# A change to a kernel

A Trainium2 kernel in Tile. Each change is traced through the code before it is run; then its result is given, and at the end why.

## The reference

~~~python
import math
import jax, jax.numpy as jnp
from jax import lax
import numpy as np
D_MODEL = 1024
BATCH = 1
SEQ = 256
DEPTH = 2
N_HEADS = 4
HEAD_DIM = 64
V_DIM = 2 * HEAD_DIM
ATTN_QK = N_HEADS * 2 * HEAD_DIM
ATTN_V = N_HEADS * V_DIM
ROPE_THETA = 10000.0
Q_BLOCK = 128
CONV_CH = 512
CONV_K = 31
CONV_PAD = (CONV_K - 1) // 2
IN_SPLITS = (ATTN_QK, 2 * ATTN_QK, 2 * ATTN_QK + ATTN_V,
             2 * ATTN_QK + ATTN_V + 2 * CONV_CH)
IN_COLS = 2 * ATTN_QK + ATTN_V + 2 * CONV_CH + 2 * D_MODEL
D_FF = 2816
N_EXPERTS = 8
TOP_K = 2
D_EXPERT = 3584
N_DENSE = (DEPTH + 1) // 2
N_MOE = DEPTH // 2
PLE_DIM = 256
EPS = 1e-6
kernel_name = "hybrid_diffattn_conformer_moe_encoder"
def rms_norm(x, g):
    xf = x.astype(jnp.float32)
    y = xf * lax.rsqrt(jnp.mean(xf * xf, axis=-1, keepdims=True) + EPS)
    return (y * g.astype(jnp.float32)).astype(x.dtype)
def layer_norm(x, g, b):
    xf = x.astype(jnp.float32)
    mu = jnp.mean(xf, axis=-1, keepdims=True)
    xc = xf - mu
    y = xc * lax.rsqrt(jnp.mean(xc * xc, axis=-1, keepdims=True) + EPS)
    return (y * g.astype(jnp.float32) + b.astype(jnp.float32)).astype(x.dtype)
def rope_tables(seq, dtype):
    inv_freq = ROPE_THETA ** (-jnp.arange(0, HEAD_DIM, 2, dtype=jnp.float32) / HEAD_DIM)
    ang = jnp.arange(seq, dtype=jnp.float32)[:, None] * inv_freq[None, :]
    return jnp.cos(ang).astype(dtype), jnp.sin(ang).astype(dtype)
def apply_rope(t, cos, sin):
    t1, t2 = jnp.split(t, 2, axis=-1)
    c = cos[:, None, None, :]
    s = sin[:, None, None, :]
    return jnp.concatenate([t1 * c - t2 * s, t2 * c + t1 * s], axis=-1)
def diff_attention(q, k, v, lam):
    b, s = q.shape[0], q.shape[1]
    nb = s // Q_BLOCK
    qb = q.reshape(b, nb, Q_BLOCK, N_HEADS, 2, HEAD_DIM).transpose(1, 0, 2, 3, 4, 5)
    scale = HEAD_DIM ** -0.5
    def one_block(qi):
        sc = jnp.einsum('bqhcd,bkhcd->bhcqk', qi, k).astype(jnp.float32) * scale
        pr = jax.nn.softmax(sc, axis=-1)
        a = pr[:, :, 0] - lam * pr[:, :, 1]
        return jnp.einsum('bhqk,bkhe->bqhe', a.astype(v.dtype), v)
    o = lax.map(one_block, qb)
    return o.transpose(1, 0, 2, 3, 4).reshape(b, s, N_HEADS, V_DIM)
def conformer_conv(u, conv_w, conv_b, ln_g, ln_b, w_out):
    a, g = jnp.split(u, 2, axis=-1)
    z = a * jax.nn.sigmoid(g)
    z = lax.conv_general_dilated(
        z, conv_w[:, None, :], window_strides=(1,), padding=[(CONV_PAD, CONV_PAD)],
        dimension_numbers=('NWC', 'WIO', 'NWC'), feature_group_count=CONV_CH) + conv_b
    z = jax.nn.silu(layer_norm(z, ln_g, ln_b))
    return z @ w_out
def swiglu(h, w_gu, w_down):
    g, u = jnp.split(h @ w_gu, 2, axis=-1)
    return (jax.nn.silu(g) * u) @ w_down
def moe_swiglu(h, w_router, b_router, we_gu, we_down):
    b, s, d = h.shape
    t = h.reshape(b * s, d)
    logits = (t @ w_router).astype(jnp.float32) + b_router.astype(jnp.float32)
    top_v, top_i = lax.top_k(logits, TOP_K)
    top_w = jax.nn.softmax(top_v, axis=-1)
    combine = jnp.sum(jax.nn.one_hot(top_i, N_EXPERTS, dtype=jnp.float32) * top_w[..., None], axis=1)
    combine = combine.astype(h.dtype)
    out = jnp.zeros_like(t)
    for e in range(N_EXPERTS):
        out = out + combine[:, e:e + 1] * swiglu(t, we_gu[e], we_down[e])
    return out.reshape(b, s, d)
def setup_inputs(seed: int = 0) -> dict:
    key = jax.random.key(seed)
    ks = iter(jax.random.split(key, 40))
    def w(shape, fan_in):
        return jax.random.normal(next(ks), shape, jnp.float32) * (fan_in ** -0.5)
    def gain(shape):
        return 1.0 + 0.02 * jax.random.normal(next(ks), shape, jnp.float32)
    def bias(shape, scale=0.02):
        return scale * jax.random.normal(next(ks), shape, jnp.float32)
    return {
        "x": jax.random.normal(next(ks), (BATCH, SEQ, D_MODEL), jnp.float32),
        "p": jax.random.normal(next(ks), (DEPTH, BATCH, SEQ, PLE_DIM), jnp.float32),
        "g_mix": gain((DEPTH, D_MODEL)),
        "w_in": w((DEPTH, D_MODEL, IN_COLS), D_MODEL),
        "lam": 0.1 * jax.random.normal(next(ks), (DEPTH, 4, HEAD_DIM), jnp.float32),
        "g_subln": gain((DEPTH, V_DIM)),
        "w_attn_out": w((DEPTH, ATTN_V, D_MODEL), ATTN_V),
        "conv_w": w((DEPTH, CONV_K, CONV_CH), CONV_K),
        "conv_b": bias((DEPTH, CONV_CH)),
        "conv_ln_g": gain((DEPTH, CONV_CH)),
        "conv_ln_b": bias((DEPTH, CONV_CH)),
        "w_conv_out": w((DEPTH, CONV_CH, D_MODEL), CONV_CH),
        "w_o": w((DEPTH, D_MODEL, D_MODEL), D_MODEL),
        "g_ffn": gain((DEPTH, D_MODEL)),
        "w_ff_gu": w((N_DENSE, D_MODEL, 2 * D_FF), D_MODEL),
        "w_ff_down": w((N_DENSE, D_FF, D_MODEL), D_FF),
        "w_router": w((N_MOE, D_MODEL, N_EXPERTS), D_MODEL),
        "b_router": bias((N_MOE, N_EXPERTS), 0.01),
        "we_gu": w((N_MOE, N_EXPERTS, D_MODEL, 2 * D_EXPERT), D_MODEL),
        "we_down": w((N_MOE, N_EXPERTS, D_EXPERT, D_MODEL), D_EXPERT),
        "g_ple": gain((DEPTH, D_MODEL)),
        "w_ple_gate": w((DEPTH, D_MODEL, D_MODEL), D_MODEL),
        "w_ple_proj": w((DEPTH, PLE_DIM, D_MODEL), PLE_DIM),
        "g_final": gain((D_MODEL,)),
    }
def reference(x, p, g_mix, w_in, lam, g_subln, w_attn_out, conv_w, conv_b, conv_ln_g,
              conv_ln_b, w_conv_out, w_o, g_ffn, w_ff_gu, w_ff_down, w_router, b_router,
              we_gu, we_down, g_ple, w_ple_gate, w_ple_proj, g_final):
    b, s, _ = x.shape
    cos, sin = rope_tables(s, x.dtype)
    for i in range(DEPTH):
        h = rms_norm(x, g_mix[i])
        q, k, v, u, gl = jnp.split(h @ w_in[i], IN_SPLITS, axis=-1)
        q = apply_rope(q.reshape(b, s, N_HEADS, 2, HEAD_DIM), cos, sin)
        k = apply_rope(k.reshape(b, s, N_HEADS, 2, HEAD_DIM), cos, sin)
        v = v.reshape(b, s, N_HEADS, V_DIM)
        lam_init = 0.8 - 0.6 * math.exp(-0.3 * i)
        lf = lam[i].astype(jnp.float32)
        lam_full = (jnp.exp(jnp.sum(lf[0] * lf[1])) - jnp.exp(jnp.sum(lf[2] * lf[3]))
                    + lam_init)
        o = diff_attention(q, k, v, lam_full)
        o = rms_norm(o, g_subln[i]) * (1.0 - lam_init)
        attn_d = o.reshape(b, s, ATTN_V) @ w_attn_out[i]
        conv_d = conformer_conv(u, conv_w[i], conv_b[i], conv_ln_g[i], conv_ln_b[i],
                                w_conv_out[i])
        ga, gc = jnp.split(gl, 2, axis=-1)
        x = x + (jax.nn.sigmoid(ga) * attn_d + jax.nn.sigmoid(gc) * conv_d) @ w_o[i]
        h = rms_norm(x, g_ffn[i])
        if i % 2 == 0:
            x = x + swiglu(h, w_ff_gu[i // 2], w_ff_down[i // 2])
        else:
            m = i // 2
            x = x + moe_swiglu(h, w_router[m], b_router[m], we_gu[m], we_down[m])
        h = rms_norm(x, g_ple[i])
        x = x + jax.nn.sigmoid(h @ w_ple_gate[i]) * (p[i] @ w_ple_proj[i])
    return rms_norm(x, g_final)
_drawn_inputs = setup_inputs
def setup_inputs(seed=0):
    import zlib
    import numpy as np
    out = dict(_drawn_inputs(seed))
    spreads = {}
    factors = {'g_subln': 12.343,
     'conv_ln_g': 5.968,
     'conv_ln_b': 13.487,
     'b_router': 39.6,
     'g_ple': 54.07,
     'g_final': 8.339,
     'g_ffn': 4.422}
    for name, (base, spread) in spreads.items():
        noise = np.random.default_rng([zlib.crc32(name.encode()), seed]).standard_normal(out[name].shape)
        drawn = base * np.exp(spread * noise) if base else spread * noise
        out[name] = __import__('jax').numpy.asarray(drawn.astype(out[name].dtype))
    for name, factor in factors.items():
        out[name] = (out[name] * factor).astype(out[name].dtype)
    return out
~~~

## The kernel

This version passes the check below. Parts that the changes do not touch are left out, as marked.

~~~python
import math
from contextlib import ExitStack
import numpy as np
import concourse.bass as bass
import concourse.tile as tile
from concourse import mybir
from concourse._compat import with_exitstack
F32 = mybir.dt.float32
F32R = mybir.dt.float32r
BF16 = mybir.dt.bfloat16
I32 = mybir.dt.int32
AF = mybir.ActivationFunctionType
ALU = mybir.AluOpType
AX = mybir.AxisListType
P = 128
SEQ = 256
NT = SEQ // P
D = 1024
KD = D // P
NH = 4
DFF = 2816
NE = 8
DE = 3584
PLE = 256
# ... lines 25 to 31 stand in the diff
    def __getitem__(self, idx):
        return Split(self.hi[idx], self.lo[idx])
@with_exitstack
def encoder_kernel(ctx: ExitStack, tc: tile.TileContext, A: dict, out: bass.AP):
    nc = tc.nc
    const = ctx.enter_context(tc.tile_pool(name="const", bufs=1))
    stat = ctx.enter_context(tc.tile_pool(name="stat", bufs=2))
    acts = ctx.enter_context(tc.tile_pool(name="acts", bufs=1))
# ... lines 40 to 45 stand in the diff
    def bank():
        return psum["mm"].tile([P, 512], F32, tag="mm", name="mm")
    def trbank():
        return psum["tr"].tile([P, 512], F32, tag="tr", name="tr") if psum["tr"] else bank()
    x = const.tile([P, NT, D], F32, name="x")
    x_in = A["x"][0].rearrange("(t p) c -> p t c", p=P)
    nc.sync.dma_start(x[:, :, 0:512], x_in[:, :, 0:512])
    ident = const.tile([P, P], F32, name="ident")
    nc.scalar.dma_start(ident, A["c_ident"])
    setup_mem = acts.tile([P, KD * 2 * SEQ], F32, tag="hTa", name="setup")
# ... lines 56 to 87 left out
    iota = const.tile([P, 2, P], F32, name="iota")
# ... lines 89 to 107 left out
        pt = trbank()
# ... lines 109 to 111 left out
        for src, dst in ((vecs, gcols), (cwr[0], cw[0]), (cwr[1], cw[1])):
# ... lines 113 to 133 left out
    def transposes(srcs, pt):
        for i, v in enumerate(srcs):
            nc.tensor.transpose(pt[:, i * P:(i + 1) * P], v, ident)
    class Rows:
        def __init__(self, src, gname, gk0, tag):
            self.src, self.gname, self.gk0 = src, gname, gk0
            self.tag, self.h = tag, None
            self.ss = None
        def T(self, kp):
# ... lines 143 to 148 left out
            if self.gname is None:
                hi, lo = self.h[:, 2 * kp:2 * kp + 2, 0, :], self.h[:, 2 * kp:2 * kp + 2, 1, :]
# ... lines 151 to 153 left out
            for k in range(2):
                kt = 2 * kp + k
                g, hi = col(self.gname, self.gk0 + kt), self.h[:, kt, 0, :]
# ... lines 157 to 163 left out
        def squares(self, half):
# ... lines 165 to 168 left out
            for t in range(NT):
                scr = acts.tile([P, 512], BF16, tag="scr", name="scr")
                nc.scalar.activation(scr, self.src[:, t, half * 512:(half + 1) * 512], AF.Square,
                                     accum_out=self.ss[:, t, half:half + 1])
            if half == 1:
                s = stat.tile([P, NT], F32, tag="ss1", name="ss1")
                nc.vector.tensor_tensor(s, self.ss[:, :, 0], self.ss[:, :, 1], op=ALU.add)
                self.rstd = rsqrt_mean(s, D, NT)
        def lhs(self, k, t):
            ts = slice(t * P, (t + 1) * P)
            return Split(self.h[:, k, 0, ts], self.h[:, k, 1, ts])
    class Weights:
# ... lines 181 to 187 stand in the diff
            for k in range(0, a, self.step):
                src = raw[:, k:k + self.step, :]
                hi = wsp.tile([P, self.step, b], F32R, tag="wH", name="wH")
                nc.scalar.copy(hi, src)
                lo = wsp.tile([P, self.step, b], F32R, tag="wL", name="wL")
                nc.vector.tensor_tensor(lo, src, hi.bitcast(F32), op=ALU.subtract)
                self.parts.append(Split(hi, lo))
        def at(self, k, cols=slice(None)):
            return self.parts[k // self.step][:, k % self.step, cols]
    def passes(a, b):
        return ((a.hi, b.hi), (a.lo, b.hi), (a.hi, b.lo))
    def panel(lhs, w, nk, width=512, hooks={}, ready=(), block=None):
        ps = [bank() for _ in range(NT)]
        k0, ready = 0, list(ready)
# ... lines 202 to 217 left out
        pt = trbank()
# ... lines 219 to 223 left out
        nc.vector.tensor_tensor(d.lo, v, d.hi.bitcast(F32), op=ALU.subtract)
# ... lines 225 to 227 left out
    def mixer(i, nm, nxt, start=None):
        block = 4 if i == 0 else None
        w_in = kview(A["w_in"][i])
        cols = lambda c0, n=512: w_in[:, :, c0:c0 + n]
        with tc.tile_pool(name=f"mix{i}", bufs=1) as mp:
# ... lines 233 to 235 left out
            oT = mp.tile([P, NH, 2, SEQ], F32R, name="oT")
            gate = [mp.tile([P, NT, D], F32, name=f"gate{b}") for b in range(2)]
            acc = mp.tile([P, 4, SEQ], F32, name="acc")
# ... lines 239 to 242 left out
            def gate_panel(b, half, hooks={}):
                sig_gate(b, half, panel(nm.lhs, cols(2560 + b * D + half * 512), KD, hooks=hooks))
            with tc.tile_pool(name=f"att{i}", bufs=1) as ap, tc.tile_pool(name=f"attw{i}", bufs=2) as aw:
# ... lines 246 to 264 left out
                pg = panel(nm.lhs, cols(2048, 256), KD, 256, {0: start} if start else {})
                glu(0, pa, pg)
                pa = panel(nm.lhs, cols(1792, 256), KD, 256)
                pg = panel(nm.lhs, cols(2304, 256), KD, 256, {4: lambda: glu_T(0)})
# ... lines 269 to 326 left out
                def weights_T():
                    for hp in range(2):
                        pt = trbank()
                        transposes([av[2 * hp + h][:, kt * P:(kt + 1) * P] for h in range(2) for kt in range(NT)], pt)
                        aT = aw.tile([P, 2, NT, P], F32, tag="aT", name="aT")
# ... lines 332 to 334 left out
                def values(t):
                    po = bank()
                    for h in range(NH):
                        for kt in range(NT):
                            nc.tensor.matmul(po[:, h * P:(h + 1) * P], av[h, "T"][:, kt, :],
                                             v[:, kt, h * P:(h + 1) * P], start=kt == 0, stop=kt == NT - 1)
                    ss = stat.tile([P, NH], F32, tag="sso", name="sso")
                    for h in range(NH):
                        scr = aw.tile([P, P], F32, tag="scro", name="scro", bufs=1)
                        nc.scalar.activation(scr, po[:, h * P:(h + 1) * P], AF.Square, accum_out=ss[:, h:h + 1])
                    ro = rsqrt_mean(ss, P, NH)
                    o = aw.tile([P, NH, P], F32, tag="o", name="o", bufs=1)
                    for h in range(NH):
                        nc.scalar.activation(o[:, h, :], po[:, h * P:(h + 1) * P], AF.Copy, scale=ro[:, h:h + 1])
                    av["o"] = o
                def values_T(t):
                    pt = trbank()
                    transposes([av["o"][:, h, :] for h in range(NH)], pt)
                    ptv = pt.rearrange("p (a b) -> p a b", a=NH)
                    hi, lo = oT[:, :, 0, t * P:(t + 1) * P], oT[:, :, 1, t * P:(t + 1) * P]
                    nc.scalar.activation(hi, ptv, AF.Copy, scale=gsub[i])
                    nc.vector.scalar_tensor_tensor(lo, ptv, gsub[i], hi.bitcast(F32), op0=ALU.mult, op1=ALU.subtract)
                scores(0)
                gate_panel(0, 0)
                weights_T()
# ... lines 360 to 369 stand in the diff
                        if k == 0:
                            for c in range(2 * half, 2 * half + 2):
                                nc.vector.tensor_scalar(acc[:, c, :], zT[:, c, k:k + SEQ], wk[c],
                                                        col("conv_b", 4 * i + c), op0=ALU.mult, op1=ALU.add)
                        elif k in ACT_TAPS:
                            pr = mp.tile([P, 2, SEQ], F32, tag="tap", name="tap", bufs=2)
                            for c in range(2):
                                nc.scalar.activation(pr[:, c, :], zT[:, 2 * half + c, k:k + SEQ], AF.Copy,
                                                     scale=wk[2 * half + c])
                            nc.vector.tensor_tensor(acc[:, hs, :], acc[:, hs, :], pr, op=ALU.add)
# ... lines 380 to 397 left out
                def conv_T():
                    for pr in range(2):
                        pt = trbank()
                        transposes([zn[t][:, (2 * pr + c) * P:(2 * pr + c + 1) * P] for c in range(2) for t in range(NT)],
                                   pt)
                        for c in range(2):
                            ch = 2 * pr + c
                            nc.scalar.activation(acc[:, ch, :], pt[:, c * SEQ:(c + 1) * SEQ], AF.Silu,
                                                 scale=col("conv_ln_g", 4 * i + ch), bias=col("conv_ln_b", 4 * i + ch))
                        d, src = cT[:, 2 * pr:2 * pr + 2], acc[:, 2 * pr:2 * pr + 2, :]
                        nc.scalar.copy(d[:, :, 0, :], src)
                        nc.vector.tensor_tensor(d[:, :, 1, :], src, d[:, :, 0, :].bitcast(F32), op=ALU.subtract)
                def branch(b, src, wname, half, hooks={}):
                    w = kview(A[wname][i])
                    ps = panel(lambda k, t: Split(src[:, k, 0, t * P:(t + 1) * P], src[:, k, 1, t * P:(t + 1) * P]),
                               w[:, :, half * 512:(half + 1) * 512], 4, hooks=hooks)
                    for t in range(NT):
                        g, g0 = (gate[j][:, t, half * 512:(half + 1) * 512] for j in (b, 0))
                        nc.vector.tensor_tensor(g, ps[t], g, op=ALU.mult)
# ... lines 417 to 426 stand in the diff
                for half in range(2):
                    hooks = {4: lambda: mT.part(1)} if half == 0 else {6: lambda: nxt.part(0)}
                    ps = panel(mT.lhs, w[:, :, half * 512:(half + 1) * 512], KD, hooks=hooks)
                    for t in range(NT):
                        add_x(t, half, ps[t])
    def ffn(nm, nxt):
        with tc.tile_pool(name="ffn", bufs=1) as fp, tc.tile_pool(name="ffnw", bufs=2) as fw:
            w_gu, w_dn = kview(A["w_ff_gu"][0]), kview(A["w_ff_down"][0])
            nf = DFF // P
            aT = Split(fp.tile([P, nf, SEQ], F32R, name="aTH"), fp.tile([P, nf, SEQ], F32R, name="aTL"))
# ... lines 437 to 441 left out
            for c0 in range(0, DFF, 512):
                w = min(512, DFF - c0)
                pg = panel(nm.lhs, w_gu[:, :, c0:c0 + w], KD, w, {2 if c0 == 0 else 4: flush})
# ... lines 445 to 451 left out
            for half in range(2):
                ps = panel(lambda k, t: aT[:, k, t * P:(t + 1) * P], w_dn[:, :, half * 512:(half + 1) * 512], nf,
                           hooks={4: flush} if half == 0 else {nf - 2: lambda: nxt.part(0)})
                for t in range(NT):
                    add_x(t, half, ps[t])
    class Embedding:
        def __init__(self, i, pool):
            self.i, self.pool = i, pool
            self.pr = pool.tile([P, NT, PLE], F32, name="pr")
            nc.scalar.dma_start(self.pr, A["p"][i, 0].rearrange("(t p) c -> p t c", p=P))
# ... lines 462 to 488 left out
    def route(rp, slots, nm, emb, pp):
# ... lines 490 to 503 left out
        for kt in range(KD):
# ... lines 505 to 507 left out
        pt = trbank()
# ... lines 509 to 517 left out
        for j in range(2):
# ... lines 519 to 530 left out
            if j == 0:
                lg2 = rp.tile([P, NT, NE], F32, name="lg2")
                nc.vector.scalar_tensor_tensor(lg2, o, -3.0e38, lg, op0=ALU.mult, op1=ALU.add)
                lg = lg2
        mask = rp.tile([P, NT, NE], BF16, name="mask")
        nc.vector.tensor_tensor(mask, oh[0], oh[1], op=ALU.add)
        pc = trbank()
        nc.tensor.matmul(pc[:, 0:NE], upp, mask[:, 0, :], start=True, stop=True)
        nc.tensor.matmul(pc[:, NE:2 * NE], ones, mask[:, 0, :], start=True, stop=False)
        nc.tensor.matmul(pc[:, NE:2 * NE], upp, mask[:, 1, :], start=False, stop=True)
        nc.tensor.matmul(pc[:, 2 * NE:3 * NE], ones, mask[:, 0, :], start=True, stop=False)
        nc.tensor.matmul(pc[:, 2 * NE:3 * NE], ones, mask[:, 1, :], start=False, stop=True)
        pos = rp.tile([P, NT, NE], F32, name="pos")
# ... lines 544 to 550 stand in the diff
        ht = acts.tile([P, 2, NT, D], F32R, tag="hTa", name="hTa")
        h = Split(ht[:, 0], ht[:, 1])
        with tc.high_priority(offset=500):
            for t in range(NT):
                hf = rp.tile([P, D], F32, name="hf", bufs=2)
                nc.vector.scalar_tensor_tensor(hf, x[:, t, :], rstd[:, t:t + 1], gB, op0=ALU.mult, op1=ALU.mult)
# ... lines 557 to 563 stand in the diff
        nc.scalar.activation(wts[:, 1, :], dif, AF.Exp)
        nc.vector.tensor_scalar(wts[:, 0, :], wts[:, 1, :], 1.0, None, op0=ALU.add)
        nc.vector.reciprocal(wts[:, 0, :], wts[:, 0, :])
        nc.vector.tensor_tensor(wts[:, 1, :], wts[:, 1, :], wts[:, 0, :], op=ALU.mult)
        cmb = rp.tile([P, NT, NE], F32, name="cmb")
        for j in range(2):
            nc.vector.tensor_tensor(oh[j], oh[j], wts[:, j, :].unsqueeze(2).to_broadcast([P, NT, NE]), op=ALU.mult)
        nc.vector.tensor_tensor(cmb, oh[0], oh[1], op=ALU.add)
        key = rp.tile([P, NE], F32, name="key")
        nc.vector.scalar_tensor_tensor(key, pc[:, 2 * NE:3 * NE], float(NE), iota[:, 0, 0:NE],
# ... lines 574 to 577 left out
        order = rp.tile([P, 8], U32, name="order")
        nc.vector.max_index(order, skey, key)
        ids = acts.tile([P, NE], I32, name="ids")
# ... lines 581 to 590 left out
        rcmb = acts.tile([P, NT, NE], F32, name="rcmb")
        rpos = acts.tile([P, NT, NE], F32, name="rpos")
# ... lines 593 to 606 left out
        rest = acts.tile([P, 2, NE], I32, name="rest")
        nc.vector.tensor_scalar(sov, sov, 0.0, None, op0=ALU.max)
        nc.vector.tensor_copy(rest[:, 0, :], sov)
        oidf = acts.tile([P, NE], F32, name="oidf")
        nc.vector.tensor_copy(oidf, oidx)
        osel = rp.tile([P, NE, NE], F32, name="osel")
        nc.vector.tensor_tensor(osel, iota[:, 0:1, 0:NE].to_broadcast([P, NE, NE]),
                                oidf.unsqueeze(2).to_broadcast([P, NE, NE]), op=ALU.is_equal)
        oexp = rp.tile([P, NE], F32, name="oexp")
# ... lines 616 to 626 stand in the diff
    NJ = DE // 512
    def half_up(e, j, b):
        c0 = b * DE + j * 512
        ps = [bank() for _ in e.tiles]
        for k0 in range(0, KD, 4):
            wt = Weights(e.w_gu[:, k0:k0 + 4, c0:c0 + 512])
            for k in range(4):
                for i, tl in enumerate(e.tiles):
                    pairs = tl.pairs(tl.xe[:, k0 + k, :], wt.at(k))
                    for n, (l, r) in enumerate(pairs):
# ... lines 637 to 639 left out
    def narrow_sum(ps, mw):
        up = mw.tile([P, 256], F32, tag="up", name="up")
        nc.scalar.copy(up[0:64, :], ps[64:128, 0:256])
        nc.scalar.copy(up[64:128, :], ps[0:64, 256:512])
        nc.vector.tensor_tensor(up[0:64, :], ps[0:64, 0:256], up[0:64, :], op=ALU.add)
        nc.vector.tensor_tensor(up[64:128, :], ps[64:128, 256:512], up[64:128, :], op=ALU.add)
        return up
    def silu(e, ps, mw):
        out = []
        for tl, p in zip(e.tiles, ps):
            if tl.wide:
                s = mw.tile([P, 512], F32, tag="s", name="s")
# ... lines 652 to 658 stand in the diff
    def times_up(e, ps, sil, mw):
        for tl, p, s in zip(e.tiles, ps, sil):
            nc.vector.tensor_tensor(s, s, p if tl.wide else narrow_sum(p, mw), op=ALU.mult)
    def act_rows(e, acts_, mw):
# ... lines 663 to 677 stand in the diff
            ats.append(aT)
        return ats
    def down(e, j, ats):
        for tl in e.tiles:
            if j == 0 or tl.acc is not None:
                tl.y = [bank(), bank()]
        first = [j == 0 or tl.acc is not None for tl in e.tiles]
        last = [j == NJ - 1 or tl.acc is not None for tl in e.tiles]
        for kk in range(2):
            wt = Weights(e.w_dn[:, 4 * j + 2 * kk:4 * j + 2 * kk + 2, :])
            for k in range(2):
                f = 2 * kk + k
                for i, tl in enumerate(e.tiles):
                    for half in range(2):
                        pairs = tl.pairs(ats[i][:, f, :], wt.at(k, slice(half * 512, (half + 1) * 512)))
                        for n, (l, r) in enumerate(pairs):
                            nc.tensor.matmul(tl.y[half], l, r, start=(first[i] and f == 0 and n == 0),
                                             stop=(last[i] and f == 3 and n == len(pairs) - 1))
        for tl in e.tiles:
            if tl.acc is not None:
                for half in range(2):
                    d = tl.acc[:, half * 512:(half + 1) * 512]
                    if j == 0:
# ... lines 701 to 757 stand in the diff
        return (A["we_gu"][0, bass.ds(e, 1)].rearrange("o (k p) c -> p (o k) c", p=P),
# ... lines 759 to 836 stand in the diff
            with tc.tile_pool(name=f"rest{u}", bufs=1) as mp, tc.tile_pool(name=f"restw{u}", bufs=2) as mw:
                e = nc.values_load(rest[0:1, 1, u:u + 1], engines=[mybir.EngineType.SP], min_val=0, max_val=NE - 1)
                pick = mp.tile([P, NE], F32, name="pick")
                nc.vector.tensor_scalar(pick, iota[:, 0, 0:NE], oidf[:, u:u + 1], None, op0=ALU.is_equal)
                base = mp.tile([P, 1], F32, name="base")
                nc.vector.tensor_tensor(base, pick[:, 1:2], pick[:, 6:7], op=ALU.subtract)
                nc.vector.tensor_tensor(base, base, pick[:, 7:8], op=ALU.subtract)
                nc.vector.tensor_scalar(base, base, 64.0, float(P), op0=ALU.mult, op1=ALU.add)
                sel = mp.tile([P, NT, 2 * P], F32R, name="sel")
                c = []
                for t in range(NT):
                    pc = mp.tile([P, 2], F32, name="pc", bufs=2)
                    for k, src in enumerate((pos, cmb)):
                        w = mp.tile([P, NE], F32, name="w8", bufs=2)
                        nc.vector.tensor_tensor(w, pick, src[:, t, :], op=ALU.mult)
                        nc.vector.tensor_reduce(pc[:, k:k + 1], w, axis=AX.X, op=ALU.add)
                    nc.vector.tensor_tensor(pc[:, 0:1], pc[:, 0:1], base, op=ALU.subtract)
                    nc.vector.tensor_scalar(sel[:, t, :], iota.rearrange("p a b -> p (a b)"), pc[:, 0:1], None,
# ... lines 855 to 865 stand in the diff
                unit(u)
                if u < 2:
                    units(u + 1)
        units(0)
    order = {mybir.EngineType.PE}
    dense = ExitStack()
    open_psum(dense, mm=6, tr=2)
    psum["hTb"] = dense.enter_context(tc.tile_pool(name="hTb", bufs=1))
    with tc.manual_schedule(engines=order):
# ... lines 875 to 879 left out
        with tc.tile_pool(name="ple0", bufs=1) as pool:
# ... lines 881 to 884 left out
            nm = Rows(x, "g_mix", KD, "hTb")
            pp = pool.tile([P, NT, D], F32, name="pp")
            emb.project(pp, 0, 1)
            ple_rows.part(1)
            ple(0, ple_rows, pp, pool, last_hooks={6: lambda: nm.part(0)})
        moe_rows = Rows(x, "g_ffn", KD, "hTb")
        mixer(1, nm, moe_rows)
# ... lines 892 to 898 stand in the diff
        banks = ExitStack()
        open_psum(banks, mm=8)
        psum["tr"] = None
        moe_main(r, slots)
        experts.close()
    ahead = ExitStack()
    ap = ahead.enter_context(tc.tile_pool(name="ahead", bufs=1, side="right"))
    w_gate, ready = kview(A["w_ple_gate"][1])[:, :, 0:512], []
    for k in range(0, KD, 4):
        ready.append(ap.tile([P, 4, 512], F32, name=f"ahead{k}"))
# ... lines 909 to 932 left out
        ple(1, nm, pp, lp, ready=ready, cuts=(0, 512, 768, D), finished=finished)
# ... lines 934 to 971 left out
~~~

## The check

Each version is built for the chip and then run in the instruction-level simulator with its race detector on. The run must end, and the outputs must be finite and agree with the reference within bounds. A version can fail by a data race, a semaphore race, a deadlock, NaN or inf, wrong values, a read of memory that it has not written, or a refusal by the build. The simulator fills memory that was never written with NaN and refuses most reads of bytes that still belong to an earlier tile. Tile gives a tile its slot at its first write; tiles of one tag take their slots in the order in which the code first writes them, while other ready work may be reordered; a deadlock over slots is found when the kernel is built. The race detector takes semaphore waits and drains, with what follows from them, as order. Queue order serves between TensorE's matmuls and transposes, except in the row-tile case below; on another engine it does not order a compute instruction's write after an earlier compute instruction's read, whatever the distance. It also counts as data races, when nothing orders them, two engines on one PSUM bank and 32-partition quadrant, reads included; two matmuls from different row tiles of one tiling mode into one bank and quadrant; and two Pool instructions in which different Q7 cores both read or both write the same 16 partitions, the cores being counted from each operand's start partition. A wait on an engine's compute instruction covers its earlier compute instructions. Most reads of SBUF or PSUM bytes last written under another tensor's name are refused, padding included.

## Change 1, to the kernel above

~~~diff
--- before.py
+++ after.py
@@ -25,7 +25,7 @@
 CK = 31
 CPAD = 15
 EPS = 1e-6
-ACT_TAPS = range(2, CK, 5)
+ACT_TAPS = range(2, CK, 6)
 class Split:
     def __init__(self, hi, lo):
         self.hi, self.lo = hi, lo
@@ -40,6 +40,7 @@
     wraw = ctx.enter_context(tc.tile_pool(name="wraw", bufs=4))
     wsp = ctx.enter_context(tc.tile_pool(name="wsp", bufs=6))
     psum = {}
+    more_raw = [wraw]
     def open_psum(stack, **bufs):
         for tag, n in bufs.items():
             psum[tag] = stack.enter_context(tc.tile_pool(name=tag, bufs=n, space=bass.MemoryType.PSUM))
@@ -181,7 +182,8 @@
         def __init__(self, ap, raw=None):
             a, b = ap.shape[1], ap.shape[2]
             if raw is None:
-                raw = wraw.tile([P, a, b], F32, tag="raw", name="raw")
+                more_raw.append(more_raw.pop(0))
+                raw = more_raw[-1].tile([P, a, b], F32, tag="raw", name="raw")
                 nc.sync.dma_start(raw, ap)
             self.step = max(1, a // 2)
             self.parts = []
@@ -360,10 +362,9 @@
                 scores(1)
                 gate_panel(0, 1, {4: lambda: values(0)})
                 weights_T()
-                gate_panel(1, 0, {2: lambda: values_T(0), 4: lambda: values(1)})
-                gate_panel(1, 1, {4: lambda: values_T(1)})
+                gate_panel(1, 0, {2: lambda: values(1), 4: lambda: values_T(0), 7: lambda: values_T(1)})
             with tc.tile_pool(name=f"cnv{i}", bufs=1) as cp:
-                for half in range(2):
+                def conv(half):
                     hs = slice(2 * half, 2 * half + 2)
                     for k in range(CK):
                         wk = [cw[i][:, k * 4 + c:k * 4 + c + 1] for c in range(4)]
@@ -417,10 +418,12 @@
                         if b == 1:
                             nc.vector.tensor_tensor(g0, g, g0, op=ALU.add)
                 mT = Rows(gate[0], None, 0, "hTa")
+                conv(0)
+                conv(1)
                 branch(0, oT, "w_attn_out", 0)
+                branch(0, oT, "w_attn_out", 1)
                 conv_norm()
-                branch(0, oT, "w_attn_out", 1)
-                conv_T()
+                gate_panel(1, 1, {5: conv_T})
                 branch(1, cT, "w_conv_out", 0)
                 branch(1, cT, "w_conv_out", 1, {3: lambda: mT.part(0)})
                 w = kview(A["w_o"][i])
@@ -544,7 +547,7 @@
         nc.vector.scalar_tensor_tensor(pos.rearrange("p t e -> p (t e)"), pc[:, 0:2 * NE], 1.0,
                                        mask.rearrange("p t e -> p (t e)"), op0=ALU.add, op1=ALU.mult)
         nc.vector.tensor_scalar(pos, pos, -1.0, None, op0=ALU.add)
-        sel0 = slots.tile([P, NT, 2 * P], F32R, tag="sel0", name="sel0", bufs=1)
+        sel0 = rp.tile([P, NT, 2 * P], F32R, name="sel0")
         for t in range(NT):
             nc.vector.tensor_scalar(sel0[:, t, :], iota.rearrange("p a b -> p (a b)"), pos[:, t, 0:1], None,
                                     op0=ALU.is_equal)
@@ -557,7 +560,7 @@
                 nc.scalar.copy(h.hi[:, t, :], hf)
                 nc.vector.tensor_tensor(h.lo[:, t, :], hf, h.hi[:, t, :].bitcast(F32), op=ALU.subtract)
         first = slots.tile([P, KD, 2, P], F32R, tag="xt", name="xt")
-        gather(h, lambda t: sel0[:, t, :], lambda kt, v: nc.scalar.copy(first[:, kt], v[:, :, 0:P]))
+        run(gather(h, sel0, lambda kt, v: nc.scalar.copy(first[:, kt], v[:, :, 0:P])))
         dif = rp.tile([P, NT], F32, name="dif")
         nc.vector.tensor_tensor(dif, top[1][:, :, 0], top[0][:, :, 0], op=ALU.subtract)
         wts = rp.tile([P, 2, NT], F32, name="wts")
@@ -616,11 +619,11 @@
         nc.vector.tensor_tensor(osel, osel, ordf.unsqueeze(1).to_broadcast([P, NE, NE]), op=ALU.mult)
         nc.vector.tensor_reduce(oexp, osel, axis=AX.X, op=ALU.add)
         nc.vector.tensor_copy(rest[:, 1, :], oexp)
-        return dict(h=h, sel0=sel0, first=first, cmb=rcmb, pos=rpos, ids=ids, rest=rest, oidf=oidf)
+        return dict(h=h, first=first, cmb=rcmb, pos=rpos, ids=ids, rest=rest, oidf=oidf)
     class Tile_:
-        def __init__(self, xe, selT, cmb, acc=None):
+        def __init__(self, xe, pick, cmb, acc=None):
             self.wide = isinstance(xe, Split)
-            self.xe, self.selT, self.cmb, self.acc = xe, selT, cmb, acc
+            self.xe, self.pick, self.cmb, self.acc = xe, pick, cmb, acc
             self.y = None
         def pairs(self, a, w):
             return passes(a, w) if self.wide else ((a, w.hi), (a, w.lo))
@@ -652,7 +655,7 @@
                 nc.scalar.activation(s, p, AF.Silu)
             else:
                 up = narrow_sum(p, mw)
-                s = mw.tile([P, 256], F32, tag="ns", name="ns")
+                s = mw.tile([P, 256], F32, tag="ns", name="ns", bufs=4)
                 nc.scalar.activation(s, up, AF.Silu)
             out.append(s)
         return out
@@ -663,15 +666,14 @@
         ats = []
         for tl, s in zip(e.tiles, acts_):
             if tl.wide:
-                aT = Split(mw.tile([P, 4, P], F32R, tag="aTH", name="aTH"),
-                           mw.tile([P, 4, P], F32R, tag="aTL", name="aTL"))
+                aT = Split(*[mw.tile([P, 4, P], F32R, tag=f"aT{q}", name=f"aT{q}", bufs=3) for q in "HL"])
                 act_T(aT, 0, s, 0, 512)
             else:
                 pt = trbank()
                 for f in range(2):
                     nc.tensor.transpose(pt[:, f * P:(f + 1) * P], s[:, f * P:(f + 1) * P], ident)
                 v = pt[:, :2 * P].rearrange("p (f h c) -> p f h c", f=2, h=2)
-                aT = mw.tile([P, 4, P], F32R, tag="aTn", name="aTn")
+                aT = mw.tile([P, 4, P], F32R, tag="aTn", name="aTn", bufs=3)
                 av = aT.rearrange("p (h f) c -> p f h c", h=2)
                 nc.scalar.copy(av[:, :, :, 0:64], v)
                 nc.vector.tensor_tensor(av[:, :, :, 64:128], v, av[:, :, :, 0:64].bitcast(F32), op=ALU.subtract)
@@ -701,57 +703,82 @@
                         nc.scalar.copy(d, tl.y[half])
                     else:
                         nc.vector.tensor_tensor(d, tl.y[half], d, op=ALU.add)
-    def scatter(tl, mw):
-        selT = tl.selT()
-        for half in range(2):
-            y = tl.y[half] if tl.acc is None else tl.acc[:, half * 512:(half + 1) * 512]
-            ys = Split(mw.tile([P, 512], F32R, tag="yH", name="yH"), mw.tile([P, 512], F32R, tag="yL", name="yL"))
-            nc.scalar.copy(ys.hi, y)
-            nc.vector.tensor_tensor(ys.lo, y, ys.hi.bitcast(F32), op=ALU.subtract)
-            for t in range(NT):
-                po = bank()
-                for j, r in enumerate((ys.hi, ys.lo)):
-                    nc.tensor.matmul(po, selT[:, t * P:(t + 1) * P], r, start=j == 0, stop=j == 1)
-                v = x[:, t, half * 512:(half + 1) * 512]
-                nc.vector.scalar_tensor_tensor(v, po, tl.cmb[t], v, op0=ALU.mult, op1=ALU.add)
+    class Scatter:
+        def __init__(self, tl, mw):
+            self.cmb, self.ys = tl.cmb, []
+            for half in range(2):
+                y = tl.y[half] if tl.acc is None else tl.acc[:, half * 512:(half + 1) * 512]
+                ys = Split(*[mw.tile([P, 4, P], F32R, tag=f"aT{q}", name=f"y{q}", bufs=3).rearrange("p a b -> p (a b)")
+                             for q in "HL"])
+                nc.scalar.copy(ys.hi, y)
+                nc.vector.tensor_tensor(ys.lo, y, ys.hi.bitcast(F32), op=ALU.subtract)
+                self.ys.append(ys)
+            cols = mw.tile([P, NT, P], F32, tag="cols", name="cols", bufs=1)
+            tl.pick(cols)
+            pt = trbank()
+            transposes([cols[:, t, :] for t in range(NT)], pt)
+            self.selT = mw.tile([P, SEQ], F32R, tag="selT", name="selT", bufs=1)
+            nc.vector.tensor_copy(self.selT, pt[:, :SEQ])
+        def add(self):
+            for half, ys in enumerate(self.ys):
+                for t in range(NT):
+                    po = bank()
+                    for j, r in enumerate((ys.hi, ys.lo)):
+                        nc.tensor.matmul(po, self.selT[:, t * P:(t + 1) * P], r, start=j == 0, stop=j == 1)
+                    v = x[:, t, half * 512:(half + 1) * 512]
+                    nc.vector.scalar_tensor_tensor(v, po, self.cmb[t], v, op0=ALU.mult, op1=ALU.add)
     class Expert:
         def __init__(self, weights, tiles):
             self.w_gu, self.w_dn = weights
             self.tiles = tiles
-    def run_chunks(chunks, mw, hooks={}):
-        prev = None
-        def finish(ats):
-            e, j = prev[:2]
-            down(e, j, ats)
-            if j == NJ - 1:
-                for tl in e.tiles:
-                    scatter(tl, mw)
+    def run(steps):
+        for _ in steps:
+            pass
+    def lane(chunks, mw, extra={}):
+        prev, todo, ready, along = None, [], None, iter(())
+        def spare():
+            nonlocal ready
+            if ready:
+                ready.add()
+            ready = Scatter(todo.pop(0), mw) if todo else None
+            next(along, None)
         for n, (e, j) in enumerate(chunks):
+            if j == 0:
+                run(along)
+                e = e()
+            elif prev:
+                e = prev[0]
             sil = silu(e, half_up(e, j, 0), mw)
             if prev:
                 ats = act_rows(prev[0], prev[2], mw)
+            spare()
+            yield
             times_up(e, half_up(e, j, 1), sil, mw)
+            spare()
+            yield
             if prev:
-                finish(ats)
+                down(*prev[:2], ats)
+                if prev[1] == NJ - 1:
+                    todo += prev[0].tiles
+            spare()
             prev = (e, j, sil)
-            if n in hooks:
-                hooks[n]()
-        finish(act_rows(prev[0], prev[2], mw))
+            if n in extra:
+                along = extra[n]()
+            yield
+        down(*prev[:2], act_rows(prev[0], prev[2], mw))
+        todo += prev[0].tiles
+        while todo or ready:
+            spare()
+            yield
     def gather(h, sel, dst):
         for kt in range(KD):
             pg = bank()
             for s, src in enumerate((h.hi, h.lo)):
                 for t in range(NT):
-                    nc.tensor.matmul(pg[:, s * 256:(s + 1) * 256], src[:, t, kt * P:(kt + 1) * P], sel(t),
+                    nc.tensor.matmul(pg[:, s * 256:(s + 1) * 256], src[:, t, kt * P:(kt + 1) * P], sel[:, t, :],
                                      start=t == 0, stop=t == NT - 1)
             dst(kt, pg.rearrange("p (s c) -> p s c", s=2))
-    def transposed_sel(cols, pool):
-        pt = trbank()
-        for t in range(NT):
-            nc.tensor.transpose(pt[:, t * P:(t + 1) * P], cols(t), ident)
-        selT = pool.tile([P, SEQ], F32R, tag="selT", name="selT", bufs=1)
-        nc.vector.tensor_copy(selT, pt[:, :SEQ])
-        return selT
+            yield
     def expert_weights(e):
         if isinstance(e, int):
             return kview(A["we_gu"][0, e]), kview(A["we_down"][0, e])
@@ -759,78 +786,73 @@
                 A["we_down"][0, bass.ds(e, 1)].rearrange("o (k p) c -> p (o k) c", p=P))
     def moe_main(r, slots):
         h, cmb, pos = r["h"], r["cmb"], r["pos"]
-        with tc.tile_pool(name="moe", bufs=1) as mp, tc.tile_pool(name="moew", bufs=2) as mw:
-            iota2 = iota.rearrange("p a b -> p (a b)")
-            def pick(dst, ramp, t, i):
-                nc.vector.tensor_scalar(dst, ramp, pos[:, t, i:i + 1], None, op0=ALU.is_equal)
+        ramp = iota.rearrange("p a b -> p (a b)")
+        with tc.tile_pool(name="raw2", bufs=2) as raw2, tc.tile_pool(name="moe", bufs=1) as mp, tc.tile_pool(name="moew", bufs=2) as mw:
+            def pick(dst, first, t, i):
+                n = dst.shape[1]
+                nc.vector.tensor_scalar(dst, ramp[:, first:first + n], pos[:, t, i:i + 1], None, op0=ALU.is_equal)
             def weights_of(i):
                 if i == 0:
                     return expert_weights(0)
                 return expert_weights(nc.values_load(r["ids"][0:1, i:i + 1], engines=[mybir.EngineType.SP],
                                                      min_val=0, max_val=NE - 1))
-            def rows_of(n, sel2):
-                xts = [slots.tile([P, KD, 2, P], F32R, tag="xt", name="xt") for m in range(n)]
+            def wide(xt, i):
+                def cols(dst):
+                    for t in range(NT):
+                        pick(dst[:, t, :], 0, t, i)
+                return Tile_(Split(xt[:, :, 0, :], xt[:, :, 1, :]), cols, [cmb[:, t, i:i + 1] for t in range(NT)])
+            def narrow(xn, first, i, acc=None):
+                def cols(dst):
+                    for t in range(NT):
+                        for k in range(2):
+                            pick(dst[:, t, k * 64:(k + 1) * 64], first, t, i)
+                return Tile_(xn.rearrange("p k s c -> p k (s c)"), cols, [cmb[:, t, i:i + 1] for t in range(NT)], acc)
+            more_raw[:] = [wraw] * 4 + [raw2] * 2
+            tiles = {0: [wide(r["first"], 0)]}
+            def wide_rows(*ranks):
+                sel = mw.tile([P, NT, 2 * P], F32R, tag="sel", name="sel", bufs=1)
+                for t in range(NT):
+                    for m in range(2):
+                        pick(sel[:, t, m * P:(m + 1) * P], 0, t, ranks[m % len(ranks)])
+                xts = [slots.tile([P, KD, 2, P], F32R, tag="xt", name="xt") for i in ranks]
+                yield
                 def dst(kt, v):
-                    for m in range(n):
-                        nc.scalar.copy(xts[m][:, kt], v[:, :, m * P:(m + 1) * P])
-                gather(h, sel2, dst)
-                return xts
-            def wide(xt, i, cols):
-                return Tile_(Split(xt[:, :, 0, :], xt[:, :, 1, :]),
-                             lambda: transposed_sel(lambda t: cols(t).bitcast(F32), mw),
-                             [cmb[:, t, i:i + 1] for t in range(NT)])
-            sel0 = r["sel0"]
-            e0 = Expert(weights_of(0), [wide(r["first"], 0, lambda t: sel0[:, t, 0:P])])
-            sel = mp.tile([P, NT, 6, P], F32R, name="sel")
-            seln = mp.tile([P, NT, 4, 64], F32R, name="seln")
-            ex = {0: e0}
-            def wide_pair(i):
-                xts = rows_of(min(2, 6 - i), lambda t: sel[:, t, i - 1:i + 1, :].rearrange("p a b -> p (a b)"))
-                return [wide(xt, i + m, lambda t, m=m: sel[:, t, i - 1 + m, :]) for m, xt in enumerate(xts)]
-            def after_start():
-                for t in range(NT):
-                    for i in range(1, 6):
-                        pick(sel[:, t, i - 1, :], iota[:, 0, :], t, i)
-                    pick(sel[:, t, 5, :], iota[:, 1, :], t, 5)
-                    pick(seln[:, t, 0, :], iota[:, 1, 0:64], t, 1)
-                    pick(seln[:, t, 1, :], iota[:, 0, 0:64], t, 6)
-                    pick(seln[:, t, 2, :], iota[:, 0, 0:64], t, 7)
-                    pick(seln[:, t, 3, :], iota[:, 1, 64:128], t, 1)
-                first = wide_pair(1)
+                    for m, xt in enumerate(xts):
+                        nc.scalar.copy(xt[:, kt], v[:, :, m * P:(m + 1) * P])
+                yield from gather(h, sel, dst)
+                for i, xt in zip(ranks, xts):
+                    tiles[i] = [wide(xt, i)]
+            def narrow_rows(*slots64):
+                sel = mw.tile([P, NT, 2 * P], F32R, tag="sel", name="sel", bufs=1)
+                for t in range(NT):
+                    for m in range(4):
+                        i, first = slots64[m % 3]
+                        pick(sel[:, t, m * 64:(m + 1) * 64], first, t, i)
                 xn = mp.tile([P, KD, 3, 2, 64], F32R, tag="xn", name="xn")
-                gather(h, lambda t: seln[:, t].rearrange("p a b -> p (a b)"),
-                       lambda kt, v: nc.scalar.copy(xn[:, kt].rearrange("p m s c -> p s m c"),
-                                                    v[:, :, 0:192].rearrange("p s (m c) -> p s m c", m=3)))
-                def narrow(m, i, acc):
-                    def twice(t):
-                        return seln[:, t, m:m + 1, :].to_broadcast([P, 2, 64]).rearrange("p a b -> p (a b)")
-                    def selT():
-                        d = mw.tile([P, NT, 2, 64], F32, tag="dup", name="dup", bufs=1)
-                        nc.vector.tensor_copy(d, seln[:, :, m:m + 1, :].to_broadcast([P, NT, 2, 64]).bitcast(F32))
-                        return transposed_sel(lambda t: d[:, t].rearrange("p a b -> p (a b)"), mw)
-                    return Tile_(xn[:, :, m].rearrange("p k s c -> p k (s c)"), selT,
-                                 [cmb[:, t, i:i + 1] for t in range(NT)], acc)
-                ex[1] = Expert(weights_of(1), [first[0], narrow(0, 1, mp.tile([P, D], F32, name="acc"))])
-                ex[6] = Expert(weights_of(6), [narrow(1, 6, None)])
-                ex[7] = Expert(weights_of(7), [narrow(2, 7, None)])
-                ex[2] = Expert(weights_of(2), [first[1]])
-            def second_pair():
-                for i, tl in zip((3, 4), wide_pair(3)):
-                    ex[i] = Expert(weights_of(i), [tl])
-            def third():
-                ex[5] = Expert(weights_of(5), wide_pair(5))
-            order = [(0, j) for j in range(NJ)]
-            small = [(6, j) for j in range(NJ)] + [(7, j) for j in range(NJ)]
-            for j in range(NJ):
-                order += [(1, j)] + small[2 * j:2 * j + 2]
-            for i in range(2, 6):
-                order += [(i, j) for j in range(NJ)]
-            hooks = {1: after_start, NJ + 2: second_pair, 5 * NJ + 2: third}
-            class Chunks:
-                def __iter__(self):
-                    for i, j in order:
-                        yield ex[i], j
-            run_chunks(Chunks(), mw, hooks)
+                yield
+                yield from gather(h, sel, lambda kt, v: nc.scalar.copy(
+                    xn[:, kt].rearrange("p m s c -> p s m c"), v[:, :, 0:192].rearrange("p s (m c) -> p s m c", m=3)))
+                for m, (i, first) in enumerate(slots64):
+                    acc = mp.tile([P, D], F32, name="acc") if i == 1 else None
+                    tiles.setdefault(i, []).append(narrow(xn[:, :, m], first, i, acc))
+            def start():
+                yield from wide_rows(1, 2)
+                yield from narrow_rows((1, P), (6, 0), (7, 0))
+            def chunks(*ranks):
+                return [((lambda i=i: Expert(weights_of(i), tiles[i])), j) for i in ranks for j in range(NJ)]
+            main = lane(chunks(0, 1, 2, 3, 4, 5), mw, {0: start, 2 * NJ + 2: lambda: wide_rows(3, 4),
+                                                       3 * NJ + 1: lambda: wide_rows(5)})
+            small = lane(chunks(6, 7), mw)
+            for _ in range(3 * NJ):
+                next(main)
+            busy, n = True, 0
+            while busy:
+                next(main)
+                n += 1
+                for _ in range(1 if n % 3 else 2):
+                    busy = next(small, small) is not small
+            run(main)
+            more_raw[:] = [wraw]
     def moe_rest(r):
         h, cmb, pos, rest, oidf = r["h"], r["cmb"], r["pos"], r["rest"], r["oidf"]
         def unit(u):
@@ -855,11 +877,11 @@
                                             op0=ALU.is_equal)
                     c.append(pc[:, 1:2])
                 xt = mp.tile([P, KD, 2, P], F32R, name="xt")
-                gather(h, lambda t: sel[:, t, :], lambda kt, v: nc.scalar.copy(xt[:, kt], v[:, :, 0:P]))
-                tl = Tile_(Split(xt[:, :, 0, :], xt[:, :, 1, :]),
-                           lambda: transposed_sel(lambda t: sel[:, t, 0:P].bitcast(F32), mw), c)
-                ex = Expert(expert_weights(e), [tl])
-                run_chunks([(ex, j) for j in range(NJ)], mw)
+                run(gather(h, sel, lambda kt, v: nc.scalar.copy(xt[:, kt], v[:, :, 0:P])))
+                def cols(dst):
+                    nc.vector.tensor_copy(dst, sel[:, :, 0:P].bitcast(F32))
+                ex = Expert(expert_weights(e), [Tile_(Split(xt[:, :, 0, :], xt[:, :, 1, :]), cols, c)])
+                run(lane([(lambda: ex, j) for j in range(NJ)], mw))
         def units(u):
             n = nc.values_load(rest[0:1, 0, u:u + 1], min_val=0, max_val=SEQ * NE)
             with tc.If(n > 0):
@@ -892,7 +914,7 @@
         pp1 = ctx.enter_context(tc.tile_pool(name="pp1", bufs=1, side="right"))
         pp = pp1.tile([P, NT, D], F32, name="pp")
         experts = ExitStack()
-        slots = experts.enter_context(tc.tile_pool(name="slots", bufs=4, side="right"))
+        slots = experts.enter_context(tc.tile_pool(name="slots", bufs=3, side="right"))
         with tc.tile_pool(name="route", bufs=1) as rp:
             r = route(rp, slots, moe_rows, Embedding(1, rp), pp)
         dense.close()
~~~

### Trace

1. Hunks, in the diff's order.
 - `ACT_TAPS` step 5 becomes 6: which conv taps use the `tap` tiles.
 - `more_raw` list, and `Weights` rotating over it: tag `raw`, pools `wraw` and later `raw2`.
 - `mixer` attention tail: the hooks of `gate_panel(1, 0)` become `{2: values(1), 4: values_T(0), 7: values_T(1)}`, and `gate_panel(1, 1)` leaves the block.
 - `conv(half)` becomes a function; both `branch(0, ...)` calls precede `conv_norm`; `gate_panel(1, 1, {5: conv_T})`.
 - `sel0` moves from `slots` to `rp`; `gather` becomes a generator driven by `run`; `Tile_` takes `pick`.
 - `ns` bufs 4; `aTH`, `aTL`, `aTn` bufs 3.
 - `Scatter` with `add`, whose `ys` share tags `aTH`/`aTL`; `cols` and `selT` with bufs 1.
 - `lane`, the new `moe_main`, `moe_rest` through `lane`; `slots` bufs 4 to 3.

2. Taps. `range(2, 31, 6)` is 2, 8, 14, 20, 26. `k == 0` is tested first and stays the initial write of `acc`. Taps 7, 12, 17, 22, 27 leave the ACT branch for the branch in the left-out lines, and 8, 14, 20, 26 join it. `pr` is written for both `c` before its add. Nothing new is read.

3. `Weights`. `more_raw.append(more_raw.pop(0))` on `[wraw]` gives `wraw` again. In `moe_main` it holds four `wraw` and two `raw2` entries, matching bufs 4 and 2, and is reset to `[wraw]` at the end. `raw2` closes after the last lane. Is a closed pool used later? `more_raw[:] = [wraw]` closes that.

4. Attention tail. What carries a block's result from `values` to `values_T`? `values(t)` ends with `av["o"] = o`; `values_T(t)` transposes `av["o"][:, h, :]` and writes `oT[:, :, 0, t * P:(t + 1) * P]`. The key `"o"` has no `t` in it.
 Old calls: `values(0)` in `gate_panel(0, 1)` at 4; `values_T(0)` at 2 of `gate_panel(1, 0)`; `values(1)` at 4; `values_T(1)` in `gate_panel(1, 1)`. Each store was consumed before the next.
 New calls: `values(0)` in `gate_panel(0, 1)` at 4 sets `av["o"]` to block 0's tile. `weights_T()` follows, now for block 1. Then in `gate_panel(1, 0)`, hook 2 runs `values(1)`, which sets `av["o"]` to block 1's tile. Hook 4 runs `values_T(0)`, which reads that entry.

5. Could the name still yield block 0's data? The lookup happens when the hook is called, and hook 2 comes before hook 4 as `k` rises through the panel. Block 0's `o` stays only in the local of a finished call. Neither function is altered by the diff. So `values_T(0)` puts block 1's rows into `oT[..., 0:128]`, and hook 7's `values_T(1)` puts the same rows into `oT[..., 128:256]`. Tile's dependency tracking orders these reads after block 1's writes correctly, so the data are finite, written and unraced, but belong to tokens 128 to 255.

6. Is there a slot problem with `o`, bufs=1? Block 0's tile has no reader now, so it is free after its ACT writes; block 1's takes the slot. Both transposes read the live second tile under its own name. No stale read and no cycle.

7. How large is the effect? `oT` feeds `branch(0, oT, "w_attn_out", half)` for all rows in both layers. Tokens 0 to 127 receive the normalised attention output of tokens 128 to 255, scaled by `gsub`, in which `g_subln` is near 12. The query-dependent outputs differ by row, and the error enters `x` through `w_o` and goes on into the routing of layer 1. That is no rounding difference.

8. Moved panel and branches. `gate_panel(1, 1)` fills `gate[1]`'s second half before `branch(1, cT, "w_conv_out", 1)`, its first reader. `conv_T` at 5 comes after `conv_norm` and before `branch(1, ...)`. `mT.part(0)` comes later than the panel's last `nm.lhs`. These orders hold.

9. `lane` counts. `start` is set after chunk 0; chunks 1 to 6 give 18 `next` calls, and chunk 7 with `j == 0` does `run(along)` before `e()`, so `tiles[1]` holds both tiles and 6 and 7 exist. `small` is first advanced after that main step. `wide_rows(3, 4)` set at n = 16 follows the last `half_up` of expert 1 at n = 13, so the three `xt` slots suffice; `wide_rows(5)` at 22 follows expert 2's at 20.

10. Shared tags. A `Scatter` holds two `aTH` slots until the same lane's next `spare`, and main's `act_rows` holds one: 3 of 3. Do both lanes hold a `Scatter` at once? Main's first ones are made at main steps 24, 45 and 46. Small step 24 falls at loop count 18 (18 + 6), main step 39; small step 43 falls at loop count 33, main step 54. No overlap, so `selT` and `cols` with one slot do not close a cycle either. `ns`: two per lane, four.

11. PSUM, 8 banks: while `down` of expert 1 runs, wide `y` 2, narrow `y` 2 and small `y` 2 make 6; the `half_up` banks are consumed beforehand by `silu` or `times_up`. No shortage.

12. SBUF: freed are one `xt` 8 KiB, `sel0` in `slots` 2, `sel` 6, `seln` 2, `yH`/`yL` 8, `dup` 1, together 27 KiB. Added are `raw2` 16, third `aTH`/`aTL` 4, `aTn` 2, `ns` 2, `sel` 2, `cols` 1, together 27 KiB. The total of the MoE phase does not grow. No GpSimd operand on PSUM is added; the Trainium skill's PSUM page forbids that, and `Scatter` evacuates PSUM on ScalarE and VectorE.

13. `rpos` column 0 is now read through `wide(r["first"], 0)`; the lines filling it are left out, so nothing is rested on it.

14. Weighing: the expert lanes, slots and banks close by count. The fault of steps 4 and 5 is certain on every schedule, because it is fixed when the hooks are called: block 0 of the attention output is overwritten in name by block 1's. The forecast is a build and a run that end with finite outputs outside the bounds.

Verdict before the run: it gives wrong values (chance of passing: 4 in 100).

### Result

The version gave wrong values.

~~~text
output 0 (1, 256, 1024): relative error 9.108e-01 (under 2e-2 is asked for); farthest at (0, 111, 973): -25.15167808532715 for 22.86672019958496
~~~

## Trying a fix

Steps 4 and 5 found this fault: `values_T(0)` reads block 1's `av["o"]`. Element (0, 111, 973), -25.15 for 22.87, lies among tokens 0 to 127, as step 7 expects. The repair consumes block 0 before `values(1)`, which suits the single key and `bufs=1` without more SBUF.

~~~diff
--- before.py
+++ after.py
@@ -363,5 +363,5 @@
                 gate_panel(0, 1, {4: lambda: values(0)})
                 weights_T()
-                gate_panel(1, 0, {2: lambda: values(1), 4: lambda: values_T(0), 7: lambda: values_T(1)})
+                gate_panel(1, 0, {2: lambda: values_T(0), 4: lambda: values(1), 7: lambda: values_T(1)})
             with tc.tile_pool(name=f"cnv{i}", bufs=1) as cp:
                 def conv(half):
~~~

Each `av["o"]` entry is now transposed before its key and its one slot are reused, so both halves of `oT` hold their own block. All three hooks stay in the panel, with no new tile or bank. The remaining risk is a second fault hidden by the large error, most likely in the rewritten expert lanes or in the left-out lines that fill `rpos`; the counts of steps 9 to 12 speak against the former. Chance of passing: 88 in 100.

The patched version passed the check.

The pass confirms the hook order as the fault, and no second one shows in this check; the patched version was not run on a chip. The patch cures the fault. It gives up having `values(1)` ahead of `values_T(0)`; keeping that would take a block index in the `"o"` key and probably a second slot for `o`, which was not tried. The lane, slot and tap hunks passed together and are not proven singly.

## Why change 1 failed

The deciding rule comes from the code: a dictionary entry is looked up when the hook runs, not when the hook is written. Before the change the call order alone protected these lines, since each `values_T` ran before the next `values` rebound the entry. A chip would be harmed as well, because the emitted program itself computes the wrong rows; not run there.

The trace in hindsight. Steps 4 and 5 decided it, and both hold.

The recounted figures hold: 18 calls of `next(along)` over chunks 1 to 6, small step 43 at loop count 33 and main step 54, and 27 KiB freed against 27 KiB added.

The hook order in step 5 ("as `k` rises through the panel") rests on left-out lines of `panel`; the results agree with it. Step 13 named its own left-out lines. The patched version keeps the lane, slot, bank and space changes and passes, which answers the doubts of steps 9 to 12 for the check, though not for a chip.

To carry over. When hooks that produce and consume a value are re-ordered, check whether the value travels under a name without an index; if so, each consumer must run before the next producer rebinds it.
